# A change to a kernel

A Trainium2 kernel in raw Bass. Each change is traced through the code before it is run; then its result is given, and at the end why.

## The inputs

From the reference program:

~~~python
D_MODEL = 1024
BATCH = 1
SEQ = 256
DEPTH = 1
MIX_WIDTH = D_MODEL
N_MLSTM_HEADS = 4
MLSTM_HEAD_DIM = 128
MLSTM_WIDTH = N_MLSTM_HEADS * MLSTM_HEAD_DIM
N_SB_HEADS = 8
SB_HEAD_DIM = 64
SB_WIDTH = N_SB_HEADS * SB_HEAD_DIM
CONV_WIDTH = 4
MLSTM_CHUNK = 128
SB_BLOCK = 128
PROJ_WIDTH = 4 * MLSTM_WIDTH + 2 * N_MLSTM_HEADS + 3 * SB_WIDTH
PROJ_SPLITS = (2 * MLSTM_WIDTH, 3 * MLSTM_WIDTH, 4 * MLSTM_WIDTH,
               4 * MLSTM_WIDTH + N_MLSTM_HEADS, 4 * MLSTM_WIDTH + 2 * N_MLSTM_HEADS)
MEM_TOKENS = 256
N_XATTN_HEADS = 4
XATTN_HEAD_DIM = D_MODEL // N_XATTN_HEADS
PEER_HEADS = 8
PEER_N_KEYS = 128
PEER_N_EXPERTS = PEER_N_KEYS * PEER_N_KEYS
PEER_TOPK = 16
PEER_QUERY_DIM = 256
PEER_HALF = PEER_QUERY_DIM // 2
PEER_CHUNK = 128
EPS = 1e-6
DEPTH_2 = 2
N_META = 16
D_CONV = 512
CONV_A_WIDTH = 3
DN_HEADS = 4
DN_HEAD_DIM = 128
DN_DIM = DN_HEADS * DN_HEAD_DIM
DN_CONV_WIDTH = 4
DN_CHUNK = 64
D_MIX = D_CONV + DN_DIM
SWA_HEADS = 16
SWA_KV_HEADS = 4
def setup_inputs(seed=0):
    out = dict(first_inputs(seed))
    for name, value in second_inputs(seed + 1).items():
        if name != "x":
            out[name + "_2"] = value
    return out
def setup_inputs(seed=0):
    import zlib
    import numpy as np
    out = dict(_drawn_inputs(seed))
    spreads = {}
    factors = {'conv_b': 2.932,
     'igate_b': 64.0,
     'mlstm_norm_g': 3.519,
     'sb_norm_g': 3.438,
     'xattn_norm_g': 8.0,
     'mem_norm_g': 8.0,
     'ffn_norm_g': 7.608,
     'dn_norm_w_2': 3.315,
     'swa_q_norm_w_2': 8.0,
     'swa_k_norm_w_2': 8.0,
     'swa_sinks_2': 8.0}
    for name, (base, spread) in spreads.items():
        noise = np.random.default_rng([zlib.crc32(name.encode()), seed]).standard_normal(out[name].shape)
        drawn = base * np.exp(spread * noise) if base else spread * noise
        out[name] = __import__('jax').numpy.asarray(drawn.astype(out[name].dtype))
    for name, factor in factors.items():
        out[name] = (out[name] * factor).astype(out[name].dtype)
    return out
~~~

## The kernel

This version passes the check below. Parts that the changes do not touch are left out, as marked.

~~~python
from contextlib import ExitStack
import numpy as np
import concourse.bass as bass
from concourse import mybir
F32 = mybir.dt.float32
F32R = mybir.dt.float32r
U32 = mybir.dt.uint32
ALU = mybir.AluOpType
ACT = mybir.ActivationFunctionType
AX = mybir.AxisListType
P = 128
T1 = 256
T2 = 272
# ... lines 14 to 32 left out
    at, out = 0, {}
# ... lines 34 to 66 left out
        self.sems, self.marks, self.ends, self.e, self.sem, self.final = sems, {}, {}, None, None, False
# ... lines 68 to 71 left out
    def up(self, *key):
        assert self.marks.get(key, (self.sem,))[0] is self.sem
        self.n += 1
        self.marks[key] = (self.sem, self.n)
        self.ends[self.name] = (self.sem, self.n)
        return self.sem, 1
    def at(self, *key):
        return self.marks[key] if self.final else self.marks.get(key, (self.sem, 0))
    def now(self):
        return self.sem, self.n
    def end(self, name):
        return self.ends.get(name, (self.sem, 0)) if self.final else (self.sem, 0)
    def wait_ge(self, sem, value):
        if value and self.passed.get(sem.name, 0) < value:
            self.passed[sem.name] = value
            self.e.wait_ge(sem, value)
# ... lines 88 to 204 left out
def build(nc, d):
    top = ExitStack()
    with top:
        def sbuf(ctx, name, shape, dt=F32):
            return ctx.enter_context(nc.sbuf_tensor(name, shape, dt))
        def sem(name):
            return top.enter_context(nc.semaphore(name))
        T = Lane({s: sem(f"tensor_{s}") for s in STAGES})
        V = Lane({s: sem(f"vector_{s}") for s in STAGES})
        A = Lane({s: sem(f"scalar_{s}") for s in STAGES})
        G = Lane({s: sem(f"gpsimd_{s}") for s in STAGES})
        S = Lane({})
# ... lines 217 to 228 left out
        B = [top.enter_context(nc.psum_tensor(f"bank{i}", [P, 512], F32)) for i in range(8)]
# ... lines 230 to 232 left out
        with ExitStack() as ph:
            gains = [sbuf(ph, f"row{q}", [P, NC, T1]) for q in range(2)]
# ... lines 235 to 246 left out
        with ExitStack() as ph:
            vtok = sbuf(ph, "vtok", [P, 2, 512])
            og = sbuf(ph, "og", [P, 4, T1])
            qs = sbuf(ph, "qs", [P, 4, T1])
            ks = sbuf(ph, "ks", [P, 4, T1])
# ... lines 252 to 258 stand in the diff
        with ExitStack() as ph:
            qT = sbuf(ph, "qT", [P, 8, T1])
            O = [[sbuf(ph, f"o0{q}", [P, NC, P], F32R) for q in range(2)]]
# ... lines 262 to 266 left out
        with ExitStack() as ph:
# ... lines 268 to 272 left out
            with ExitStack() as two:
                O.append([sbuf(two, f"o1{q}", [P, NC, P], F32R) for q in range(2)])
# ... lines 275 to 302 left out
        with ExitStack() as ph:
            ain = sbuf(ph, "ain", [P, 2, 2 + T2])
            cva = sbuf(ph, "cva", [P, 2, T2])
            qkv = sbuf(ph, "qkv", [P, 12, T2])
# ... lines 307 to 318 stand in the diff
                                   for name, dims, sq in (("AT", [4], True), ("QKD", [4], True),
                                                          ("Qm", [2, 4], True), ("XX", [2, 4], True),
# ... lines 321 to 346 left out
        s_con = sem("con_loaded")
# ... lines 348 to 353 left out
        def C(name, lo=0, hi=None):
            at, n = CCOL[name]
            return con[:, at + lo:at + (n if hi is None else hi)]
# ... lines 357 to 359 left out
        ident = C("ident")
        eps = C("eps")
        SINK = vec[:, VCOL["sinks"][0]:VCOL["sinks"][0] + 16]
# ... lines 363 to 368 stand in the diff
                                 stop=(stop and k == len(pairs) - 1), skip_group_check=True)
            return ins
        def tr(out, in_, n):
            return T.e.transpose(out, in_, ident[0:n, 0:n])
        def copyA(out, in_):
            return A.e.activation(out, in_, ACT.Copy, bias=0.0, scale=1.0)
        def act(out, in_, func, bias=0.0, scale=1.0, accum=None):
            if accum is None:
                return A.e.activation(out, in_, func, bias=bias, scale=scale)
            return A.e.activation(out, in_, func, bias=bias, scale=scale, accum_out=accum)
        def stt(out, a, s, b, op0, op1):
            return V.e.scalar_tensor_tensor(out=out, in0=a, scalar=s, in1=b, op0=op0, op1=op1)
        def ts(out, a, s1, op0, s2=None, op1=None):
            if op1 is None:
                return V.e.tensor_scalar(out, a, s1, None, op0)
            return V.e.tensor_scalar(out, a, s1, s2, op0, op1)
# ... lines 385 to 416 left out
        def split_vector(n):
            w = slab(n)
            V.wait_ge(*A.at("whi", n))
            V.e.tensor_tensor(low(n), w, high(n).bitcast(F32), ALU.subtract).then_inc(*V.up("wlo", n))
# ... lines 421 to 424 left out
        def split_half_vector(i):
            hs = slice(1024 * i, 1024 * i + 1024)
            V.wait_ge(*A.at("whi", 0, i))
            V.e.tensor_tensor(low(0)[:, hs], slab(0)[:, hs], high(0)[:, hs].bitcast(F32), ALU.subtract).then_inc(*V.up("wlo", 0, i))
# ... lines 429 to 487 left out
        def proj_tok(name, i, j, lhs, block, last, ready):
# ... lines 489 to 498 left out
            if last:
                T.marks["slab", n] = T.now()
        def gain_scalar(key, src, g, width, hi, c):
            act(hi[:, c, 0:width], src[:, c, 0:width], ACT.Copy, scale=vcol(g, c)).then_inc(*A.up(key, "hi", c))
        def square_scalar(key, src, width, c, sq=sqT):
            act(sq[:, c, 0:width], src[:, c, 0:width], ACT.Square).then_inc(*A.up(key, "sq", c))
        def root_scalar(key, width, bank, rs=rsb):
            A.wait_ge(*T.at(key, "sum"))
            act(rs[:, 0:width], bank[:, 0:width], ACT.Sqrt, bias=eps).then_inc(*A.up(key, "root"))
        def gain_vector(key, src, g, width, split, c):
            hi, lo = split
            V.wait_ge(*A.at(key, "hi", c))
            stt(lo[:, c, 0:width], src[:, c, 0:width], vcol(g, c), hi[:, c, 0:width].bitcast(F32),
                ALU.mult, ALU.subtract).then_inc(*V.up(key, "lo", c))
        def norm_of_vector(key, width, rs=rsb):
            V.wait_ge(*A.at(key, "root"))
            V.e.reciprocal(rs[:, 0:width], rs[:, 0:width]).then_inc(*V.up(key, "rs"))
# ... lines 516 to 520 left out
        def squares_gpsimd(key, width, sq=sqT):
# ... lines 522 to 527 left out
        def sum_tensor(key, width, bank, sq=sqT):
            T.wait_ge(*G.at(key, "acc"))
            mm(bank[:, 0:width], [(C("o1024"), sq[:, 0, 0:width])]).then_inc(*T.up(key, "sum"))
        def columns_tensor(key, blocks, bank, rs=rsb):
            T.wait_ge(*V.at(key, "rs"))
            for n, (s, ln) in enumerate(blocks):
                ins = mm(bank[0:ln, 300 + n:301 + n], [(rs[0:1, s:s + ln], C("ones")[0:1, 0:1])])
            ins.then_inc(*T.up(key, "col"))
        def scaled_vector(to, bank, key, width, rs=rsb, np_=P):
            V.wait_ge(*V.at(key, "rs"))
            return V.e.tensor_tensor(to, bank, rs[0:np_, 0:width], ALU.mult)
        def gate_pair(g, c):
            return g[:, :, :, :].rearrange("p a c h -> p (a c h)")[:, 4 * c:4 * c + 36]
        def by_gate(x):
            return x.unsqueeze(1).unsqueeze(3).to_broadcast([P, 2, 8, 4])
# ... lines 543 to 549 stand in the diff
        def lstm_bufs(h):
            ea, ex = (t384[2 * h], t384[2 * h + 1]) if h < 3 else after_conv
# ... lines 552 to 555 left out
        def mix1_sync():
# ... lines 557 to 565 left out
            S.e.dma_start(con[:, HEAD:NCON], d["con"][:, HEAD:NCON]).then_inc(s_con, 16)
            S.e.dma_start(gates2[:, :, :, :], d["gates2"][:, :, :, :]).then_inc(s_con, 16)
# ... lines 568 to 570 left out
        def mix1_tensor():
# ... lines 572 to 601 left out
            T.wait_ge(*V.at("mrow"))
            T.wait_ge(s_con, 32)
# ... lines 604 to 625 left out
        def mlstm_tensor(h, s):
            ea, ex, b0, b1 = lstm_bufs(h)
            if s == 0:
# ... lines 629 to 631 left out
                    T.wait_ge(*V.at("ev", "w_in", 1, 1))
                if h == 2:
# ... lines 634 to 640 stand in the diff
                if h == 0:
                    T.wait_ge(*V.at("ccol"))
# ... lines 643 to 646 left out
            elif s == 7:
# ... lines 648 to 652 left out
                mm(None, [(vtok[:, 0, hc], ea[:, 0:T1], b0[:, 0:T1]), (vtok[:, 1, hc], ea[:, T1:384], b0[:, P:T1])])
                mm(None, [(C("ones"), ea[:, 0:T1], b0[:, T1:512]), (C("ones"), ea[:, T1:384], b0[:, T1 + P:512])]).then_inc(*T.up("lN", h))
            elif s == 14:
                T.wait_ge(*A.at("lsq", h))
                mm(b1[:, 0:T1], [(C("o128"), ea[:, 0:T1])]).then_inc(*T.up("lR", h))
        def mlstm_vector(h, s):
            ea, ex, b0, b1 = lstm_bufs(h)
            e0 = ex[:, 0:T1]
            if s == 2:
                V.wait_ge(*T.at("mb", h))
                V.wait_ge(*V.at("ccol"))
                V.wait_ge(*A.at("qk", 7))
                stt(ea[:, 0:T1], b0[:, 0:T1], ccol[:, 0, h:h + 1], NMI[:, 0:T1], ALU.add, ALU.add).then_inc(*V.up("t0", h))
            elif s == 3:
                stt(ea[:, T1:384], b0[:, P:T1], ccol[:, 1, h:h + 1], NMI[:, T1:384], ALU.add, ALU.add).then_inc(*V.up("t1", h))
# ... lines 668 to 671 left out
            elif s == 8:
                V.wait_ge(*T.at("lN", h))
                V.wait_ge(*A.at("tx", h))
                V.e.tensor_tensor(e0, b0[:, T1:512], e0, ALU.max).then_inc(*V.up("m0", h))
            elif s == 9:
                V.wait_ge(*V.at("m0", h))
                stt(e0, b0[:, T1:512], -1.0, e0, ALU.mult, ALU.max).then_inc(*V.up("m1", h))
            elif s == 10:
                V.wait_ge(*V.at("m1", h))
                V.e.reciprocal(e0, e0).then_inc(*V.up("m2", h))
# ... lines 682 to 685 left out
            elif s == 12:
                V.wait_ge(*V.at("m3", h))
                V.e.tensor_tensor(e0, b0[:, 0:T1], e0, ALU.mult).then_inc(*V.up("num", h))
            elif s == 16:
                V.wait_ge(*A.at("lroot", h))
                V.e.reciprocal(ea[:, 0:T1], ea[:, 0:T1]).then_inc(*V.up("rroot", h))
                V.wait_ge(*V.now())
                stt(mixed[:, h, :], e0, vcol("ml_g", h), ea[:, 0:T1], ALU.mult, ALU.mult).then_inc(*V.up("mix", h))
        def mlstm_scalar(h, s):
            ea, ex, b0, b1 = lstm_bufs(h)
# ... lines 696 to 698 left out
            elif s == 5:
                A.wait_ge(*V.at("t1", h))
                act(ex[:, 0:T1], b0[:, T1:2 * T1], ACT.Exp).then_inc(*A.up("tx", h))
# ... lines 702 to 704 left out
            elif s == 15:
                A.wait_ge(*T.at("lR", h))
                act(ea[:, 0:T1], b1[:, 0:T1], ACT.Sqrt, bias=eps).then_inc(*A.up("lroot", h))
        def stick_tensor(h, s):
            a, z, b, p, lo, hi = stick_bufs(h)
            if s == 0:
# ... lines 711 to 723 left out
                mm(b[:, T1:384], [(ks[lo:hi, p, P:T1], qs[lo:hi, p, P:T1])]).then_inc(*T.up("sS", h))
            elif s == 6:
                T.wait_ge(*V.at("sp", h))
                mm(None, [(C("ltri"), a[:, 0:T1], b[:, 0:T1]), (C("ones"), a[:, T1:384], b[:, P:T1])])
                mm(b[:, T1:384], [(C("ltri"), a[:, T1:384])]).then_inc(*T.up("sC", h))
# ... lines 729 to 734 left out
            elif s == 13 and h % 2:
                T.wait_ge(*A.at("ssq", h))
                mm(b[:, 0:T1], [(C("bd64"), z[:, 0:T1])]).then_inc(*T.up("sR", h))
        def stick_vector(h, s):
            a, z, b, p, lo, hi = stick_bufs(h)
# ... lines 740 to 756 left out
            elif s == 7:
                V.wait_ge(*T.at("sC", h))
                V.e.tensor_tensor(a[:, :], z[:, :], b[:, 0:384], ALU.subtract).then_inc(*V.up("sz", h))
            elif s == 15 and h % 2:
                V.wait_ge(*A.at("sroot", h))
                V.wait_ge(*T.at("lS", p))
                V.e.reciprocal(z[:, 0:T1], z[:, 0:T1]).then_inc(*V.up("sroot", h))
                V.wait_ge(*V.now())
                stt(mixed[:, 4 + p, :], qs[:, p, :], vcol("sb_g", p), z[:, 0:T1], ALU.mult, ALU.mult).then_inc(*V.up("mix", 4 + p))
        def stick_scalar(h, s):
            a, z, b, p, lo, hi = stick_bufs(h)
            if s == 3:
                A.wait_ge(*V.at("za", h))
                act(a[:, :], a[:, :], ACT.Exp, scale=-1.0).then_inc(*A.up("se", h))
            elif s == 4:
                A.wait_ge(*A.at("se", h))
                act(a[:, :], a[:, :], ACT.Ln, bias=1.0).then_inc(*A.up("sln", h))
# ... lines 774 to 776 left out
            elif s == 10:
                A.wait_ge(*T.at("sO", h))
                copyA(qs[lo:hi, p, :], b[lo:hi, 0:T1]).then_inc(*A.up("so", h))
# ... lines 780 to 784 left out
            elif s == 14 and h % 2:
                A.wait_ge(*T.at("sR", h))
                act(z[:, 0:T1], b[:, 0:T1], ACT.Sqrt, bias=eps).then_inc(*A.up("sroot", h))
# ... lines 788 to 805 left out
        def tap1_scalar(c):
# ... lines 807 to 811 left out
            act(cacc[:, k, :], pre[:, k, 3:3 + T1], ACT.Copy, scale=vcol("conv_w", 4 * c + 3)).then_inc(*A.up("tap1", c))
        def silu1_scalar(c):
            A.wait_ge(*V.at("cv", c, 2))
            act(qk[:, c, :], cacc[:, c % 2, :], ACT.Silu, bias=vcol("conv_b", c)).then_inc(*A.up("qk", c))
# ... lines 816 to 821 left out
        def values1_scalar(i):
            A.wait_ge(*V.at("n1", "col"))
            for j in range(2):
                A.wait_ge(*T.at("pj", "w_in", i, j))
                act(vtok[:, j, (i - 4) * 256:(i - 4) * 256 + 256], pbank("w_in", i, j)[:, 0:256], ACT.Copy,
                    scale=rcol[:, j:j + 1]).then_inc(*A.up("ev", "w_in", i, j))
# ... lines 828 to 834 left out
        def mix1_vector():
# ... lines 836 to 859 left out
            V.e.tensor_tensor(tmp, b[32:36, 0:T1], rsb[32:36, 0:T1], ALU.mult).then_inc(*V.up("gate_raw", 1))
            V.wait_ge(*V.now())
            ts(li, li, vcol("ib", 0, 4), ALU.add).then_inc(*V.up("gate_rows", 0))
            ts(tmp, tmp, vcol("fb", 0, 4), ALU.add).then_inc(*V.up("gate_rows", 1))
            V.wait_ge(*V.now())
            stt(MR, tmp, -1.0, tmp, ALU.mult, ALU.max).then_inc(*V.up("fabs"))
# ... lines 866 to 877 left out
            ts(lf, tmp, -1.0, ALU.mult, s2=0.0, op1=ALU.max).then_inc(*V.up("fneg"))
            V.wait_ge(*V.now())
            V.e.tensor_tensor(lf, lf, MR, ALU.add).then_inc(*V.up("lf"))
            V.wait_ge(*V.now())
            V.wait_ge(s_con, 32)
            V.e.tensor_tensor_scan(Bc, one1, lf, 0.0, ALU.mult, ALU.subtract).then_inc(*V.up("Bc"))
            V.wait_ge(*V.now())
            V.e.tensor_tensor(cc, li, Bc, ALU.subtract).then_inc(*V.up("cc"))
            V.wait_ge(*V.at("cc"))
# ... lines 887 to 895 stand in the diff
            V.e.tensor_copy(ccol[:, :, :].rearrange("p a b -> p (a b)"), B[3][:, 0:8]).then_inc(*V.up("ccol"))
            for x in MIX:
# ... lines 898 to 918 left out
                if name == "w_in" and i < 12:
                    V.wait_ge(*T.at("pj", name, i, j))
                    to = (qs if i < 10 else ks)[:, 2 * (i % 2) + j, :]
                    scaled_vector(to, pbank(name, i, j)[:, 0:T1], "n1", T1).then_inc(*V.up("ev", name, i, j))
# ... lines 923 to 925 left out
        def mix1_scalar():
# ... lines 927 to 950 left out
            act(MR, MR, ACT.Exp, scale=-1.0).then_inc(*A.up("fexp"))
            A.wait_ge(*A.now())
            act(MR, MR, ACT.Ln, bias=1.0).then_inc(*A.up("fln"))
# ... lines 954 to 966 left out
            for x in MIX:
# ... lines 968 to 990 left out
                if name == "w_in" and i > 11:
                    A.wait_ge(*T.at("pj", name, i, j))
                    act(vs[:, j, (i - 12) * 256:(i - 12) * 256 + 256], pbank(name, i, j)[:, 0:256], ACT.Copy,
                        scale=rcol[:, j:j + 1]).then_inc(*A.up("ev", name, i, j))
                elif name == "wkv" and i > 3:
                    A.wait_ge(*V.at("nm", "col"))
                    A.wait_ge(*T.at("pj", name, i, j))
                    act(vtm[:, j, (i - 4) * 256:(i - 4) * 256 + 256], pbank(name, i, j)[:, 0:256], ACT.Copy,
# ... lines 999 to 1006 stand in the diff
        UWAS = {(0, 1): ("xl", 0, 0), (1, 1): ("xl", 1, 0), (2, 1): ("ev", "wq", 3, 0), (3, 1): ("ev", "wq", 3, 1)}
# ... lines 1008 to 1031 left out
        def unit_vector(h, n, s):
# ... lines 1033 to 1037 left out
            elif s == 2:
                V.wait_ge(*V.at("xm", h, n))
                ts(q[:, 1:2], q[:, 0:1], -1.0 / 16.0, ALU.mult).then_inc(*V.up("xn", h, n))
            elif s == 4:
                V.wait_ge(*A.at("xe", h, n))
                V.e.reciprocal(q[:, 3:4], q[:, 2:3]).then_inc(*V.up("xr", h, n))
            elif s == 5:
                V.wait_ge(*V.at("xr", h, n))
                e = eb[h + 4 * n]
                ts(e[:, :], e[:, :], q[:, 3:4], ALU.mult).then_inc(*V.up("xp", h, n))
# ... lines 1048 to 1050 left out
            elif s == 10:
                V.wait_ge(*A.at("xh", h, n))
                hi, lo = O[n]
                cs = slice(2 * h, 2 * h + 2)
                V.e.tensor_tensor(lo[:, cs, :], b[:, 0:T1].rearrange("p (a t) -> p a t", a=2), hi[:, cs, :].bitcast(F32),
                                  ALU.subtract).then_inc(*V.up("xl", h, n))
        def unit_scalar(h, n, s):
            b = B[UBANK[h, n]]
            if s == 3:
                q = xst[:, 2 * h + n, :]
                A.wait_ge(*V.at("xn", h, n))
                act(eb[h + 4 * n][:, :], b[:, 0:T1], ACT.Exp, bias=q[:, 1:2], scale=1.0 / 16.0, accum=q[:, 2:3]).then_inc(*A.up("xe", h, n))
# ... lines 1063 to 1067 left out
        def xat_tensor_item(x):
# ... lines 1069 to 1073 left out
            elif what == "nxs":
                T.wait_ge(*G.at("nx", "acc"))
                mm(B[2][:, 0:T1], [(C("o1024"), sqT[:, 0, 0:T1])]).then_inc(*T.up("nx", "sum"))
# ... lines 1077 to 1134 left out
        def xat_vector_item(x):
            what = x[0]
            if what == "mixp":
                c = x[1]
                V.wait_ge(*A.at("mixhi", c))
                V.e.tensor_tensor(MM[1][:, c, :], mixed[:, c, :], MM[0][:, c, :].bitcast(F32), ALU.subtract).then_inc(*V.up("mixlo", c))
# ... lines 1141 to 1155 left out
            elif what == "xg":
# ... lines 1157 to 1164 left out
                to = htok[:, n, half * 512:half * 512 + 512]
# ... lines 1166 to 1471 left out
        def peer_scalar_item(x):
            if x[0] == "parts":
                ahead(N_PQ + x[1], split_scalar)
            elif x[0] == "scp":
                h = x[1]
                A.wait_ge(*T.at("sc", h))
                for n in range(2):
                    act(sc[:, n, 2 * h:2 * h + 2, :].rearrange("p a b -> p (a b)"), B[2 + h % 2][:, n * 256:n * 256 + 256],
                        ACT.Copy, scale=rcol[:, n:n + 1]).then_inc(*A.up("sc", n, h))
# ... lines 1481 to 1489 left out
            elif x[0] == "v":
# ... lines 1491 to 1495 left out
                act(a_, a_, ACT.Gelu, scale=rcol[:, n:n + 1]).then_inc(*A.up("gelu", q))
                A.wait_ge(*A.at("gelu", q))
                A.wait_ge(*V.at("gat", n, e_ // 16))
                act(a_, a_, ACT.Copy, scale=gat[:, n, e_ // 16, e_ % 16:e_ % 16 + 1]).then_inc(*A.up("act", q))
# ... lines 1500 to 1502 left out
                act(dg[q % NDG][:, :], ident, ACT.Copy, scale=acts[:, n, e_:e_ + 1]).then_inc(*A.up("diag", q))
# ... lines 1504 to 1604 left out
        def fin_vector():
            V.stage("fin")
            for c in range(NC):
                V.wait_ge(*A.at("an0", "hi", c))
                stt(HH[1][:, c, 144:T2], XR[:, c, P:T1], gfa[:, c:c + 1], HH[0][:, c, 144:T2].bitcast(F32),
                    ALU.mult, ALU.subtract).then_inc(*V.up("an0", "lo", c))
# ... lines 1611 to 1613 left out
        def fin_scalar():
            A.stage("fin")
            for half in range(2):
                A.wait_ge(*V.at("peer_x", 1, half))
                for c in range(4 * half, 4 * half + 4):
                    act(HH[0][:, c, 144:T2], XR[:, c, P:T1], ACT.Copy, scale=gfa[:, c:c + 1]).then_inc(*A.up("an0", "hi", c))
# ... lines 1620 to 1625 left out
            act(rsb[:, 16:T2], B[3][:, 16:T2], ACT.Sqrt, bias=gfa[:, 8:9]).then_inc(*A.up("an0", "root_x"))
            act(rsb[:, 0:16], B[3][:, 0:16], ACT.Sqrt, bias=eps).then_inc(*A.up("an0", "root"))
            act(rsf, B[2][:, 16:T2], ACT.Sqrt, bias=eps).then_inc(*A.up("nf", "root"))
# ... lines 1629 to 1631 left out
        NL = [[i for i, q in enumerate(LEVELS) if q < ln] for _, ln in CHUNKS]
        CSTEPS = [9 + 4 * (len(x) - 1) for x in NL]
# ... lines 1634 to 1639 stand in the diff
        CBANK = [(B[6], B[7]), (B[2], B[3]), (B[4], B[5])]
        RBANK = [(None, B[3], B[4], B[5]), (B[6], B[7], B[2], B[3]), (B[4], B[5], None, B[6])]
# ... lines 1642 to 1653 left out
        def an_sums_tensor():
            T.wait_ge(*A.at("an0", "sq", 1))
            mm(B[2][:, 144:T2], [(C("o1024"), SQL[:, c, :]) for c in range(NC)])
            mm(B[3][:, 144:T2], [(gf2(c), SQL[:, c, :]) for c in range(NC)]).then_inc(*T.up("an0", "sum"))
        def mix2_tensor():
# ... lines 1659 to 1670 left out
            for x in MIX2:
# ... lines 1672 to 1677 left out
                elif x[0] == "dcols":
                    T.wait_ge(*V.at("decay", 2))
                    T.wait_ge(*A.at("nf", "root"))
                    for ci, (s, ln) in enumerate(CHUNKS):
                        ins = mm(B[3][0:ln, 4 * ci:4 * ci + 4], [(bd[:, s:s + ln], ident[0:4, 0:4])])
# ... lines 1683 to 1692 left out
        def out2_tensor(i, j):
# ... lines 1694 to 1702 left out
            if j == 3:
                T.marks["slab", n] = T.now()
# ... lines 1705 to 1712 left out
        def part2_vector(c):
            V.wait_ge(*A.at("m2hi", c))
            V.e.tensor_tensor(HH[1][:, c, :], sqT[:, c, :], HH[0][:, c, :].bitcast(F32), ALU.subtract).then_inc(*V.up("m2lo", c))
        def delta_tensor(what, h, s):
            if what == "unit":
                q, sq = h, (bbt, kbe)[h]
                bs, bb = B[2 + 3 * q], (B[3 + 3 * q], B[4 + 3 * q])
                if s == 1:
                    T.wait_ge(*A.at("nf", "root"))
                    T.wait_ge(*A.at("usq", q, 3))
                    mm(bs[0:4, 0:T2], [(C("selc", 4 * k, 4 * k + 4), sq[:, k, :]) for k in range(4)]).then_inc(*T.up("usum", q))
                elif 4 <= s <= 7:
                    k = s - 4
                    if k == 0:
                        T.wait_ge(*V.at("urs", q))
                        T.wait_ge(*V.at("dcols", 2))
                        T.wait_ge(*V.at("dtb"))
# ... lines 1730 to 1763 stand in the diff
                    x = qkv[:, base + k, :]
                    stt(x, x, float(128 ** -0.5) if q == 0 else 1.0, B[3 + 3 * q + k % 2][:, 0:T2], ALU.mult, ALU.mult).then_inc(*V.up("unit", q, k))
            elif what == "be" and s == 1:
                b = B[(6, 7, 2, 3)[h]][:, 0:T2]
                V.wait_ge(*T.at("be", h))
                V.wait_ge(*V.at("unit", 1, h))
                V.e.tensor_tensor(kbt[:, h, :], qkv[:, 4 + h, :], b, ALU.mult).then_inc(*V.up("tk", h))
                V.wait_ge(*A.at("qkv", 8 + h))
                v_ = qkv[:, 8 + h, :]
# ... lines 1773 to 1779 stand in the diff
                o_ = kbt[:, k, :]
                stt(o_, o_, vcol("dn_g", 0), B[2 + k][:, 0:T2], ALU.mult, ALU.mult).then_inc(*V.up("on", k))
# ... lines 1782 to 1784 left out
        def delta_scalar(what, h, s):
            if what == "unit":
                q = h
                if s == 0 and q == 1:
                    unit_squares(1)
# ... lines 1790 to 1796 stand in the diff
                A.wait_ge(*T.at("usum", 0))
                copyA(bbt[:, h, :], b).then_inc(*A.up("tb", h))
                act(ebT[:, h, :], b, ACT.Exp).then_inc(*A.up("tx2", h))
            elif what == "out" and s == 0:
                A.wait_ge(*A.at("o", 2))
# ... lines 1802 to 1808 stand in the diff
            Q4, X4, Y4 = Qm[ci], XX[ci], Yb[ci]
            X, XT = X4[:, 0, :, :], X4[:, 1, :, :]
            def at(b, h):
                return b[0:ln, h * ln:h * ln + ln]
            if s == 1:
                T.wait_ge(*V.at("tv", 3))
                T.wait_ge(*A.at("tx2", 3))
                for h in range(4):
                    ins = mm(at(b0, h), [(qkv[:, 4 + h, w], kbt[:, h, w])])
# ... lines 1818 to 1822 left out
            elif s == 5:
                T.wait_ge(*V.at("XT", ci, 0))
                if ci:
                    for h in range(4):
                        for r in HALVES:
                            ins = mm(b0[r, 64 * h:64 * h + 64], [(XT[r, h, 0:64], ident[r, r])])
                else:
                    for h in range(4):
                        ins = tr(at(b0, h), XT[:, h, :], ln)
                ins.then_inc(*T.up("trX", ci))
            elif ci and 7 <= s < CSTEPS[ci] - 6:
# ... lines 1834 to 1841 left out
                elif k == 2:
                    T.wait_ge(*A.at("Y", ci, l))
                    for h in range(4):
                        for r in HALVES:
                            ins = mm(b0[r, 64 * h:64 * h + 64], [(Y4[r, h, 0:64], XT[r, h, 0:64])])
# ... lines 1847 to 1889 left out
        def chunk_vector(ci, s):
# ... lines 1891 to 1894 left out
            if s == 0:
                for h in range(4):
                    V.wait_ge(*A.at("tb", h))
                    stt(A4[:, h, :], bbt[0:ln, h, w], cols[0:ln, ci, 0, h:h + 1], NMI[0:ln, 0:ln], ALU.subtract, ALU.add).then_inc(*V.up("dm", ci, h))
            elif s == 1 and ci < 2:
                V.e.tensor_tensor(el[0:ln, ci, 0, :], bbt[0:ln, :, s0 + ln - 1], cols[0:ln, ci, 0, :], ALU.subtract).then_inc(*V.up("el", ci))
            elif s == 3:
# ... lines 1902 to 1904 left out
                if ci:
                    for i, r in enumerate(HALVES):
                        V.e.tensor_tensor(X[r, :, 64:P], heads(b0, ln)[r, :, r], A4[r, :, r], ALU.mult).then_inc(*V.up("td", ci, i))
                    up, lo = HALVES
                    V.wait_ge(*V.at("tqk", ci))
                    V.e.tensor_tensor(A4[up, :, lo], heads(b0, ln)[up, :, lo], A4[up, :, lo], ALU.mult).then_inc(*V.up("ta", ci))
                else:
                    V.wait_ge(*V.now())
                    V.e.tensor_tensor(A4[:, :, :], heads(b0, ln), A4[:, :, :], ALU.mult).then_inc(*V.up("ta", ci))
            elif s == 4 and ci:
# ... lines 1915 to 1917 left out
                V.e.tensor_tensor(XT[:, :, 0:64], wide(C("id64")), Q4[:, 0, :, 0:64], ALU.subtract).then_inc(*V.up("XT", ci, 0))
            elif s == 4:
# ... lines 1920 to 1922 left out
                V.e.tensor_tensor(XT, wide(ident[0:ln, 0:ln]), Q4[:, 0, :, :], ALU.subtract).then_inc(*V.up("XT", ci, 0))
            elif 7 <= s < CSTEPS[ci] - 2:
                l, k = 1 + (s - 7) // 4, (s - 7) % 4
                if k == 3 and ci and l == 6:
                    V.wait_ge(*T.at("YX", ci, 6))
                    ts(XT[HALVES[0], :, 64:P], packed(b0)[HALVES[0], :, :], -1.0, ALU.mult).then_inc(*V.up("XT", ci, 6))
                elif k == 3 and ci:
                    V.wait_ge(*T.at("XY", ci, l))
                    V.e.tensor_tensor(X[:, :, 0:64], X[:, :, 0:64], packed(b1), ALU.subtract).then_inc(*V.up("X", ci, l))
                    V.e.tensor_tensor(XT[:, :, 0:64], XT[:, :, 0:64], packed(b0), ALU.subtract).then_inc(*V.up("XT", ci, l))
                elif k == 3:
                    V.wait_ge(*T.at("YX", ci, l))
                    if l + 1 in NL[ci]:
                        V.wait_ge(*T.at("XY", ci, l))
                        V.e.tensor_tensor(X, X, heads(b1, ln), ALU.subtract).then_inc(*V.up("X", ci, l))
                    V.e.tensor_tensor(XT, XT, heads(b0, ln), ALU.subtract).then_inc(*V.up("XT", ci, l))
# ... lines 1939 to 1945 left out
        def chunk_scalar(ci, s):
# ... lines 1947 to 1953 left out
            elif s == 6:
                A.wait_ge(*T.at("trX", ci))
                if ci:
                    copyA(XX[ci][:, 0, :, 0:64], packed(b0)).then_inc(*A.up("X", ci))
                else:
                    copyA(XX[ci][:, 0, :, :], heads(b0, ln)).then_inc(*A.up("X", ci))
# ... lines 1960 to 2077 left out
        def tap2_scalar(i, j):
# ... lines 2079 to 2083 left out
            act(cacc2[:, k, :], pre2[:, k, 3:3 + T2], ACT.Copy, scale=vcol("dn_conv", 4 * c + 3)).then_inc(*A.up("tap2", c))
# ... lines 2085 to 2087 left out
        def side2_vector(i, j):
# ... lines 2089 to 2100 left out
            else:
# ... lines 2102 to 2108 left out
                elif part == 1:
# ... lines 2110 to 2112 left out
                    ts(cva[:, k, :], ain[:, k, 2:2 + T2], vcol("conv_a", 3 * c + 2), ALU.mult).then_inc(*V.up("ca0", c))
# ... lines 2114 to 2141 left out
        def mix2_vector():
# ... lines 2143 to 2155 left out
            V.wait_ge(*G.at("rows_zero"))
            scaled_vector(be, B[6][0:4, 0:T2], "an0", T2, np_=4).then_inc(*V.up("be_raw"))
            V.e.tensor_tensor(tmp2, B[6][32:36, 0:T2], rsb[32:36, 0:T2], ALU.mult).then_inc(*V.up("dt_raw"))
            V.wait_ge(*V.now())
            ts(tmp2, tmp2, vcol("dtb", 0, 4), ALU.add).then_inc(*V.up("dtb"))
            V.wait_ge(*V.now())
            stt(gg, tmp2, -1.0, tmp2, ALU.mult, ALU.max).then_inc(*V.up("dabs"))
# ... lines 2163 to 2215 left out
        def decay_vector():
            V.wait_ge(*A.at("dln"))
            stt(sp_, tmp2, 0.0, gg, ALU.max, ALU.add).then_inc(*V.up("dsp"))
            V.wait_ge(*V.now())
            V.wait_ge(*A.at("alog"))
            ts(gg, sp_, ea4, ALU.mult, s2=-1.0, op1=ALU.mult).then_inc(*V.up("gg"))
# ... lines 2222 to 2227 stand in the diff
                V.e.reciprocal(rsf, rsf).then_inc(*V.up("nf", "rs"))
                V.wait_ge(*V.now())
# ... lines 2230 to 2235 left out
        def mix2_scalar():
# ... lines 2237 to 2241 left out
            act(be, be, ACT.Sigmoid).then_inc(*A.up("beta"))
            A.wait_ge(*V.at("dabs"))
            act(gg, gg, ACT.Exp, scale=-1.0).then_inc(*A.up("dexp"))
            act(ea4, vcol("alog", 0, 4), ACT.Exp).then_inc(*A.up("alog"))
            A.wait_ge(*A.at("dexp"))
            act(gg, gg, ACT.Ln, bias=1.0).then_inc(*A.up("dln"))
# ... lines 2248 to 2284 left out
            square_scalar("fn0", xT, T2, c)
        def mix2_gpsimd():
# ... lines 2287 to 2294 stand in the diff
                    G.wait_ge(*A.at("tx2", 3))
                    G.wait_ge(*T.at("usum", 1))
# ... lines 2297 to 2343 left out
        def ffn_vector(l):
# ... lines 2345 to 2358 left out
            def low(c):
                V.wait_ge(*A.at("ahi", l, c))
                V.e.tensor_tensor(actT[1][:, c, 0:nt], ga[:, c % 3, 0:nt], actT[0][:, c, 0:nt].bitcast(F32), ALU.subtract).then_inc(*V.up("alo", l, c))
# ... lines 2362 to 2397 left out
        def ffn_scalar(l):
# ... lines 2399 to 2408 left out
            for c in range(22):
# ... lines 2410 to 2420 left out
                act(ga[:, s, 0:nt], gp[:, s, 2 + at - lo:2 + T2 - lo], ACT.Copy, scale=vcol(f"fc{l}", 3 * c + 2)).then_inc(*A.up("gin", l, c))
# ... lines 2422 to 2447 left out
        def ob(it):
# ... lines 2449 to 2451 left out
        def k_sum_tensor(c):
# ... lines 2453 to 2455 left out
            mm(B[2][0:4, 0:T2], [(C("selq", 16 * c, 16 * c + 4), tw[c][:, :])], c == 0, c == 1).then_inc(*T.up("rsum2", "k", c))
# ... lines 2457 to 2733 left out
        def swa_vector():
# ... lines 2735 to 2738 left out
            for x in SWA:
# ... lines 2740 to 2757 left out
                elif x[0] == "kn" and x[1] == "rcp":
                    V.wait_ge(*A.at("rroot2", "k"))
                    V.e.reciprocal(nk_[0:4, :], nk_[0:4, :]).then_inc(*V.up("rrow", "k"))
# ... lines 2761 to 2781 left out
        def swa_scalar():
            A.stage("swa")
            A.wait_ge(*T.at("pj", "dn0", 15))
            for x in SWA:
# ... lines 2786 to 2791 left out
                if x[0] == "pj" and x[1] == "sv":
# ... lines 2793 to 2796 left out
                    act(vt2[0:ln, n, :], pbank("sv", i, n)[0:ln, 0:256], ACT.Copy,
                        scale=rcol[0:ln, n:n + 1]).then_inc(*A.up("ev", "sv", i, n))
# ... lines 2799 to 2802 left out
                elif x[0] == "kn" and x[1] == "root":
                    A.wait_ge(*T.at("rsum2", "k", 1))
                    A.wait_ge(*G.at("nk_zero"))
                    act(nk_[0:4, :], B[2][0:4, 0:T2], ACT.Sqrt, bias=eps[0:4, :], scale=1.0 / 64).then_inc(*A.up("rroot2", "k"))
# ... lines 2807 to 2888 left out
def constants():
    c = np.zeros((P, NCON), np.float32)
    def put(name, a):
        at, n = CCOL[name]
        c[0:a.shape[0], at:at + n] = a
    i = np.arange(P)
    put("ident", np.eye(P))
    put("o1024", np.full((P, P), 1.0 / 1024))
    put("o128", np.full((P, P), 1.0 / 128))
    put("bd64", (i[:, None] // 64 == i[None, :] // 64) / 64.0)
    put("ltri", (i[:, None] >= i[None, :]) * 1.0)
    put("ones", np.ones((P, P)))
    z = np.zeros((P, P))
    inc = np.where(i[:, None] <= i[None, :], 0.0, NEG)
    stc = np.where(i[:, None] < i[None, :], 0.0, NEG)
# ... lines 2904 to 2913 stand in the diff
    put("id64", (j == k) * 1.0)
    m16 = np.zeros((P, 16))
    cur = np.where(i[None, :] <= i[:, None], 0.0, NEG)
    prev = np.where(i[None, :] > i[:, None], 0.0, NEG)
    put("mb1", np.concatenate([m16, prev, cur], 1))
    put("mb0", np.concatenate([m16, cur], 1))
    put("mbm", cur[0:16, 0:16])
    put("one272", np.ones((P, 272)))
    put("eps", np.full((P, 1), EPS))
    put("selc", np.broadcast_to(np.eye(4).reshape(1, 16), (P, 16)))
    sq = np.zeros((P, 8, 16))
    for q in range(8):
        sq[0:64, q, 2 * q] = sq[64:P, q, 2 * q + 1] = 1.0
    put("selq", sq.reshape(P, 128))
    return c
def pack(w, n, kc, f):
    return np.ascontiguousarray(w.reshape(kc, P, n, f).transpose(2, 1, 0, 3).reshape(n, P, kc * f))
def cols_of(a):
    a = a.reshape(a.shape[0] // P, P, -1)
    return a.transpose(1, 0, 2).reshape(P, -1)
def kernel(**inputs):
# ... lines 2935 to 2939 left out
    vec = np.zeros((P, NVEC), np.float32)
    def put(name, x):
        at, n = VCOL[name]
        vec[0:x.shape[0], at:at + n] = x
    for name, src in (("mix_g", "mix_norm_g"), ("xat_g", "xattn_norm_g"), ("mem_g", "mem_norm_g"), ("ffn_g", "ffn_norm_g"),
                      ("conv_b", "conv_b"), ("ml_g", "mlstm_norm_g"), ("sb_g", "sb_norm_g"), ("dn_g", "dn_norm_w_2")):
        put(name, cols_of(a[src][0]))
    put("fin_g", cols_of(a["final_norm_g"]))
    put("conv_w", cols_of(a["conv_w"][0].T))
    for l in range(2):
        put(f"an{l}", cols_of(a["attn_norm_w_2"][l]))
        put(f"fn{l}", cols_of(a["ffn_norm_w_2"][l]))
        put(f"fc{l}", cols_of(a["ffn_conv_w_2"][l].T))
    put("conv_a", cols_of(a["conv_a_w_2"][0].T))
    put("dn_conv", cols_of(a["dn_conv_w_2"][0].T))
    put("sq_g", cols_of(np.concatenate([a["swa_q_norm_w_2"][0]] * 2)))
# ... lines 2956 to 3002 left out
~~~

## The check

Each version is built for the chip and then run in the instruction-level simulator with its race detector on. The run must end, and the outputs must be finite and agree with the reference within bounds. A version can fail by a data race, a semaphore race, a deadlock, NaN or inf, wrong values, a read of memory that it has not written, or a refusal by the build. The simulator fills memory that was never written with NaN and refuses most reads of bytes that still belong to an earlier tile.

## Change 1, to the kernel above

~~~diff
--- before.py
+++ after.py
@@ -252,7 +252,9 @@
             vs = sbuf(ph, "vs", [P, 2, 512])
             pre = sbuf(ph, "pre", [P, 2, 3 + T1])
             cacc = sbuf(ph, "cacc", [P, 2, T1])
-            rows = sbuf(ph, "rows", [P, 8, T1])
+            rows = sbuf(ph, "rows", [P, 6, T1])
+            mrow = sbuf(ph, "mrow", [P, 2, T1], F32R)
+            sel1 = sbuf(ph, "sel1", [P, 512], F32R)
             ccol = sbuf(ph, "ccol", [P, 2, 4])
             t384 = [sbuf(ph, f"t384_{i}", [P, 384]) for i in range(8)]
         mixed = qk
@@ -307,12 +309,14 @@
             pre2 = sbuf(ph, "pre2", [P, 2, 3 + T2])
             cacc2 = sbuf(ph, "cacc2", [P, 2, T2])
             rows2 = sbuf(ph, "rows2", [P, 5, T2])
+            rows3 = sbuf(ph, "rows3", [P, 2, T2], F32R)
+            sel2 = sbuf(ph, "sel2", [P, 512], F32R)
             cols = sbuf(ph, "cols", [P, 3, 5, 4])
             bbt = sbuf(ph, "bbt", [P, 4, T2])
             ebT = sbuf(ph, "ebT", [P, 4, T2])
             kbt = sbuf(ph, "kbt", [P, 4, T2])
             kbe = sbuf(ph, "kbe", [P, 4, T2])
-            nrm = sbuf(ph, "nrm", [P, 2, T2])
+            nrm = sbuf(ph, "nrm", [P, 2, T2], F32R)
             el = sbuf(ph, "el", [P, 3, 2, 4])
             AT, QKD, Qm, XX, Yb = ([sbuf(ph, f"{name}{ci}", [ln] + dims + [ln if sq else P])
                                     for ci, (_, ln) in enumerate(CHUNKS)]
@@ -363,6 +367,12 @@
         NMI, NMS = C("nmi"), C("nms")
         def bsel(h):
             return C("sel", h * P, h * P + P)
+        def bselr(selr, h):
+            return selr[:, h * P:h * P + P]
+        def two_terms(key, to, row):
+            V.e.tensor_copy(to[0:4], row).then_inc(*V.up(key, "hi"))
+            V.wait_ge(*V.now())
+            V.e.tensor_tensor(to[32:36], row, to[0:4].bitcast(F32), ALU.subtract).then_inc(*V.up(key, "two"))
         def mm(out, pairs, start=True, stop=True):
             for k, pr in enumerate(pairs):
                 ins = T.e.matmul(pr[2] if len(pr) > 2 else out, pr[0], pr[1], start=(start and k == 0),
@@ -543,7 +553,7 @@
         MIX = order_of(MIX_ORDER)
         TB = [(0, 128), (128, 128)]
         li, lf, Bc, cc, tmp, MR = (rows[0:4, i, :] for i in range(6))
-        mrow = rows[:, 6:8, :]
+        mrow2 = mrow
         one1 = C("one272")[0:4, 0:T1]
         rsm = memT[:, 0, :]
         after_conv = [x[:, :, :].rearrange("p a t -> p (a t)")[:, 0:384] for x in (cacc, pre)]
@@ -634,7 +644,8 @@
                     T.wait_ge(*A.at("ev", "w_in", 4, 1))
                 if h == 3:
                     T.wait_ge(*V.at("num", 0))
-                mm(b0[:, :], [(bsel(h), mrow.rearrange("p a t -> p (a t)"))]).then_inc(*T.up("mb", h))
+                T.wait_ge(*G.at("selr"))
+                mm(b0[:, :], [(bselr(sel1, h), mrow2[:, :, :].rearrange("p a t -> p (a t)"))]).then_inc(*T.up("mb", h))
             elif s == 1:
                 T.wait_ge(*A.at("qk", h))
                 T.wait_ge(*A.at("qk", 4 + h))
@@ -887,9 +898,13 @@
             V.e.tensor_tensor_scan(tmp, one1, cc, 0.0, ALU.mult, ALU.max).then_inc(*V.up("cmax"))
             V.wait_ge(*V.now())
             V.wait_ge(*G.at("mrow_zero"))
-            ts(rows[0:4, 6, :], tmp, -1.0, ALU.mult).then_inc(*V.up("mrow0"))
+            ts(lf, tmp, -1.0, ALU.mult).then_inc(*V.up("mrow0"))
             V.wait_ge(*V.now())
-            V.e.tensor_tensor(rows[0:4, 7, :], rows[0:4, 6, :], Bc, ALU.subtract).then_inc(*V.up("mrow"))
+            V.e.tensor_tensor(MR, lf, Bc, ALU.subtract).then_inc(*V.up("mrow1"))
+            two_terms("mrow0", mrow2[:, 0, :], lf)
+            V.wait_ge(*V.at("mrow1"))
+            two_terms("mrow1", mrow2[:, 1, :], MR)
+            V.marks["mrow",] = V.now()
             ahead(PLACE["w_in", 6], split_vector)
             outs1_vector(7)
             V.wait_ge(*T.at("ccol"))
@@ -999,8 +1014,10 @@
                         scale=rcol[:, 2 + j:3 + j]).then_inc(*A.up("ev", name, i, j))
         def mix1_gpsimd():
             G.stage("mix1")
-            G.e.memset(mrow, 0.0).then_inc(*G.up("mrow_zero"))
+            G.e.memset(mrow[:, :, :].bitcast(F32), 0.0).then_inc(*G.up("mrow_zero"))
             squares_gpsimd("n1", T1)
+            G.wait_ge(s_con, 32)
+            G.e.tensor_copy(sel1[:, :], C("sel")).then_inc(*G.up("selr"))
             squares_gpsimd("nm", T1)
         XAT = order_of(XAT_ORDER)
         UBANK = {(0, 0): 2, (1, 0): 3, (2, 0): 6, (3, 0): 7, (0, 1): 2, (1, 1): 3, (2, 1): 0, (3, 1): 1}
@@ -1634,6 +1651,9 @@
         MIX2 = order_of(MIX2_ORDER)
         be, gg, bd, tmp2, sp_ = (rows2[0:4, i, :] for i in range(5))
         nrm4 = nrm[0:4, :, :]
+        nrm2 = nrm
+        root4 = (gg, tmp2)
+        beta2, decay2 = (rows3[:, i, :] for i in range(2))
         ea4 = cols[0:4, 0, 4, 0:1]
         LV = C("lvl").rearrange("p (l i) -> p l i", l=6)
         HALVES = (slice(0, 64), slice(64, P))
@@ -1730,34 +1750,41 @@
                         T.wait_ge(*A.at("beta"))
                     if k > 1:
                         T.wait_ge(*V.at("unit", q, k - 2))
-                    mm(bb[k % 2][:, 0:T2], [(bsel(k), nrm[:, q, :])]).then_inc(*T.up("ub", q, k))
+                    mm(bb[k % 2][:, 0:T2], [(bselr(sel2, k), nrm2[:, q, :])]).then_inc(*T.up("ub", q, k))
             elif what == "bd" and s == 0:
                 if h in (1, 2):
                     T.wait_ge(*V.at("unit", 0, h + 1))
                 else:
                     T.wait_ge(*A.at("uroot", h // 3))
-                T.wait_ge(*V.at("decay", 2))
-                mm(B[2 + h][:, 0:T2], [(bsel(h), rows2[:, 2, :])]).then_inc(*T.up("bd", h))
+                T.wait_ge(*V.at("decay2", "two"))
+                mm(B[2 + h][:, 0:T2], [(bselr(sel2, h), decay2)]).then_inc(*T.up("bd", h))
             elif what == "be" and s == 0:
                 if h < 2:
                     T.wait_ge(*V.at("unit", 1, h + 2))
                 else:
                     T.wait_ge(*A.at("tx2", h - 2))
-                T.wait_ge(*A.at("beta"))
-                mm(B[(6, 7, 2, 3)[h]][:, 0:T2], [(bsel(h), rows2[:, 0, :])]).then_inc(*T.up("be", h))
+                T.wait_ge(*V.at("beta2", "two"))
+                mm(B[(6, 7, 2, 3)[h]][:, 0:T2], [(bselr(sel2, h), beta2)]).then_inc(*T.up("be", h))
             elif what == "out" and s == 1:
                 T.wait_ge(*A.at("osq"))
                 mm(B[7][0:4, 0:T2], [(C("selc", 4 * k, 4 * k + 4), kbe[:, k, :]) for k in range(4)]).then_inc(*T.up("osum"))
             elif what == "out" and 4 <= s <= 7:
                 k = s - 4
                 T.wait_ge(*V.at("ors"))
-                mm(B[2 + k][:, 0:T2], [(bsel(k), nrm[:, 0, :])]).then_inc(*T.up("ob", k))
+                mm(B[2 + k][:, 0:T2], [(bselr(sel2, k), nrm2[:, 0, :])]).then_inc(*T.up("ob", k))
+        def root_two(q, *key):
+            V.e.reciprocal(sp_, root4[q]).then_inc(*V.up("rcp", *key))
+            V.wait_ge(*V.now())
+            V.e.tensor_copy(nrm2[0:4, q, :], sp_).then_inc(*V.up("rhi", *key))
+            V.wait_ge(*V.now())
+            V.e.tensor_tensor(nrm2[32:36, q, :], sp_, nrm2[0:4, q, :].bitcast(F32), ALU.subtract).then_inc(*V.up("rlo", *key))
         def delta_vector(what, h, s):
             if what == "unit":
                 q, base = h, (0, 4)[h]
                 if s == 3:
                     V.wait_ge(*A.at("uroot", q))
-                    V.e.reciprocal(nrm4[:, q, :], nrm4[:, q, :]).then_inc(*V.up("urs", q))
+                    root_two(q, "u", q)
+                    V.marks["urs", q] = V.now()
                 elif s > 4:
                     k = s - 5
                     V.wait_ge(*T.at("ub", q, k))
@@ -1773,7 +1800,8 @@
                 V.e.tensor_tensor(v_, v_, b, ALU.mult).then_inc(*V.up("tv", h))
             elif what == "out" and s == 3:
                 V.wait_ge(*A.at("oroot"))
-                V.e.reciprocal(nrm4[:, 0, :], nrm4[:, 0, :]).then_inc(*V.up("ors"))
+                root_two(0, "o")
+                V.marks["ors",] = V.now()
             elif what == "out" and s > 4:
                 k = s - 5
                 V.wait_ge(*T.at("ob", k))
@@ -1790,7 +1818,8 @@
                 elif s == 2:
                     A.wait_ge(*T.at("usum", q))
                     A.wait_ge(*G.at("nrm_zero"))
-                    act(nrm4[:, q, :], B[2 + 3 * q][0:4, 0:T2], ACT.Sqrt, bias=eps[0:4, :]).then_inc(*A.up("uroot", q))
+                    A.wait_ge(*V.at("decay", 2))
+                    act(root4[q], B[2 + 3 * q][0:4, 0:T2], ACT.Sqrt, bias=eps[0:4, :]).then_inc(*A.up("uroot", q))
             elif what == "bd" and s == 1:
                 b = B[2 + h][:, 0:T2]
                 A.wait_ge(*T.at("bd", h))
@@ -1802,7 +1831,7 @@
                 act(kbe[:, :, :], kbt[:, :, :], ACT.Square).then_inc(*A.up("osq"))
             elif what == "out" and s == 2:
                 A.wait_ge(*T.at("osum"))
-                act(nrm4[:, 0, :], B[7][0:4, 0:T2], ACT.Sqrt, bias=eps[0:4, :], scale=1.0 / 128).then_inc(*A.up("oroot"))
+                act(root4[0], B[7][0:4, 0:T2], ACT.Sqrt, bias=eps[0:4, :], scale=1.0 / 128).then_inc(*A.up("oroot"))
         def chunk_tensor(ci, s):
             (s0, ln), (b0, b1) = CHUNKS[ci], CBANK[ci]
             w = slice(s0, s0 + ln)
@@ -2222,6 +2251,10 @@
             V.wait_ge(*V.now())
             for ci, (s, ln) in enumerate(CHUNKS):
                 V.e.tensor_tensor_scan(bd[:, s:s + ln], C("one272")[0:4, 0:ln], gg[:, s:s + ln], 0.0, ALU.mult, ALU.add).then_inc(*V.up("decay", ci))
+            V.wait_ge(*A.at("beta"))
+            two_terms("beta2", beta2, be)
+            V.wait_ge(*V.at("decay", 2))
+            two_terms("decay2", decay2, bd)
         def final_norm_vector(c):
             if c == 0:
                 V.wait_ge(*A.at("nf", "root"))
@@ -2287,8 +2320,9 @@
             G.stage("mix2")
             G.wait_ge(*T.at("an0", "sum"))
             G.wait_ge(*V.at("gates2_f"))
-            G.e.memset(rows2[:, :, :], 0.0).then_inc(*G.up("rows_zero"))
-            G.e.memset(nrm[:, :, :], 0.0).then_inc(*G.up("nrm_zero"))
+            G.e.tensor_copy(sel2[:, :], C("sel")).then_inc(*G.up("sel2"))
+            G.e.memset(rows3[:, :, :].bitcast(F32), 0.0).then_inc(*G.up("rows_zero"))
+            G.e.memset(nrm[:, :, :].bitcast(F32), 0.0).then_inc(*G.up("nrm_zero"))
             for x in MIX2:
                 if x[0] == "kbe":
                     G.wait_ge(*V.at("tk", 3))
@@ -2904,10 +2938,10 @@
     put("nmi", np.concatenate([inc, z, inc], 1))
     put("nms", np.concatenate([stc, z, stc], 1))
     put("iota", np.broadcast_to(np.arange(16.0), (P, 16)))
-    sel = np.zeros((4, 4, P))
+    sel = np.zeros((36, 4, P))
     for h in range(4):
-        sel[h, h, :] = 1.0
-    put("sel", sel.reshape(4, 512))
+        sel[h, h, :] = sel[32 + h, h, :] = 1.0
+    put("sel", sel.reshape(36, 512))
     k, j = i[:, None] % 64, i[None, 0:64]
     lv = [((j // (2 * q) == k // (2 * q)) & (j // q % 2 == 1) & (k // q % 2 == 0)) * 1.0 for q in LEVELS[0:6]]
     put("lvl", np.concatenate(lv, 1))
~~~

### Trace

1. Hunks in order.
- Phase mix1: `rows` goes from 8 to 6 planes; `mrow` [P,2,T1] F32R and `sel1` [P,512] F32R are new.
- Phase mix2: `rows3` [P,2,T2] and `sel2` [P,512] are new; `nrm` becomes F32R.
- Helpers `bselr` and `two_terms`.
- `mrow2` is an alias of `mrow`.
- Matmul "mb" uses `sel1`/`mrow2` and waits `G.at("selr")`.
- `mix1_vector`: -max goes to `lf`, then `MR`, then two splits and a hand-set mark `("mrow",)`.
- `mix1_gpsimd`: memset through F32, a wait for `s_con` at 32, copy into `sel1`.
- `nrm2`, `root4 = (gg, tmp2)`, `beta2`, `decay2`.
- `delta_tensor`: "ub", "bd", "be", "ob" go to F32R.
- `root_two` replaces in-place reciprocals; marks `urs` and `ors` are hand-set.
- `delta_scalar`: roots go to `root4`, with a new wait for `decay 2`.
- `decay_vector` gains two splits.
- `mix2_gpsimd`: copy into `sel2`, memset of `rows3` in place of `rows2`.
- Constant `sel` grows to 36 rows.

2. Space. Mix1: rows -2048 B, mrow +2048 B, sel1 +2048 B per partition, net +2 KiB. Mix2: rows3 2·272·4 = 2176 B plus sel2 2048 B, about +4.1 KiB. The other tensors are partly left out, so no total can be formed. The shift also moves `ccol` and `t384` by 2 KiB against whatever other phases put there; those lines are not printed and stay an unresolved risk.

3. Arithmetic of the split. `sel[h,h,:] = sel[32+h,h,:] = 1.0`, so the matmul returns row h plus row 32+h. `two_terms` puts the rounded value in rows 0..3 and the residual `row - hi` in 32..35. The remaining rows come from memset zero, and `con` is zero in rows 36..127 because `c = np.zeros((P, NCON))`. The weights 1.0 are exact, so the sum is close to full fp32. Two terms suffice even for large gate sums.

4. Operands of `two_terms`. The subtract reads `row` (partition 0) and `to[0:4]` (partition 0) and writes partition 32. Both SBUF inputs start in one quadrant, so the hang that the Trainium skill describes for a vector instruction with inputs in different quadrants cannot be armed here. An output in another quadrant is legal by shape. `V.wait_ge(*V.now())` stands between the copy and the subtract, so the read after write is covered.

5. Mix1 vector chain. Is `lf` still needed when overwritten? Its last printed reader is the scan into `Bc`, followed by `V.wait_ge(*V.now())`. `MR` was last read by `tensor_tensor(lf, lf, MR, ...)`, also waited. `ts(lf, tmp, -1.0)` is waited before `MR = lf - Bc`. The split of `lf` follows a wait covering it; the split of `MR` waits `V.at("mrow1")`. The mark `("mrow",)` is set to `V.now()`, the count of the last residual, and `T.wait_ge(*V.at("mrow"))` meets exactly that key. The wait for `mrow_zero` stays ahead of all writes to `mrow`. In order.

6. Who writes `sel1` before "mb"? GpSimd's copy, increment `selr`, and `T.wait_ge(*G.at("selr"))` is just above the matmul. Its source is `con`; GpSimd waits `s_con` at 32, the sum of the two DMAs of 16, so a partial value cannot pass. Whether `sel` lies after HEAD is not printed, but the old tensor reads of it came after the same `s_con` wait. Could this wait deadlock? The sync engine issues those loads in `mix1_sync` itself; the visible lines show no dependence on "nm" squares, which are the only GpSimd work delayed.

7. Who waits for `sel2`? No line names it. Is it a race? GpSimd issues copy, memset `rows3`, memset `nrm`, each +1 on the stage semaphore. The vector engine waits `G.at("rows_zero")`, count 2 if these are the first two increments. Could `rows_zero` and `nrm_zero` supply 2 without the copy? Consecutive Pool instructions are not a barrier between cores, the Trainium skill says, yet each core starts the next instruction only after its share of the former, and completion needs all eight cores; so the copy completes before a later memset does. Count 2 therefore includes `sel2`. "ub" waits `urs`, which the vector engine increments after its `rows_zero` wait. "bd" and "be" wait `decay2`/`beta2`, also later in that queue. Closed through the vector engine.

8. `rows2` is no longer zeroed. Which reads covered all 128 partitions? `rows2[:, 2, :]` and `rows2[:, 0, :]`, both replaced by `decay2` and `beta2`. `dcols` reads `bd`, which is `rows2[0:4]`, with `ident[0:4, 0:4]`. No printed read of unwritten rows remains.

9. `nrm`. GpSimd zeroes it; the scalar engine waits `nrm_zero` before `uroot`; the vector engine waits `uroot` before writing `nrm2`. All 128 partitions are then defined for "ub". For "ob", plane 0 is rewritten in `root_two(0, "o")`; the reads of plane 0 by "ub" were each waited by the vector engine through `T.at("ub", q, k)`. Closed.

10. `root4` overwrites `gg` and `tmp2`. `gg` is read by the decay scans, `tmp2` by `dsp`; the new `A.wait_ge(*V.at("decay", 2))` covers both. `sp_` was read by `ts(gg, sp_, ...)`, earlier on the vector queue and waited. In "out", `gg` is rewritten after `osum`, long after the first reciprocal that fed "ub". No race.

11. Does the wait for `decay 2` close a cycle? `decay_vector` needs `dln`, `alog` and `beta`, all issued by the scalar engine at the head of `mix2_scalar`. Tensor "ub" already needed `dcols 2`, which needs `decay 2`. The place of the `decay_vector` call against unit steps 2 and 3 is left out; a cycle would need it later than the norm step, which nothing printed shows.

12. Matmul legality. Both operands are F32R, N is 512 or 272, and each output fits one 2 KiB bank. The memsets write zeros through a F32 bitcast. The Trainium skill does not say whether a builder asks for a rounding producer there; this stays a small risk.

13. Weighing. No certain fault is found. The riskiest new access is the tensor read of `sel2`, closed by `V.wait_ge(*G.at("rows_zero"))`. What remains is unprinted: phase overlap after the shift, the MIX2 order and space. The forecast is a pass.

Verdict before the run: it passes the check (chance of passing: 70 in 100).

### Result

The version failed with a data race.

~~~text
RaceCondition: Single-core race (core 0)
WRITE(rows2) without proper synchronization with prior op READ(rows2) which is DVE instruction #1455, but this WRITE is only synchronized with DVE instructions through #1454.
Prior Instruction I-2612 : DVE TensorTensor wait:S[vector_mix2]>=65 out=[dt.float32r@nrm_set+17408:[[544, 4], [1, 272]]] in=[dt.float32@rows2_set+1088:[[1360, 4], [1, 272]], dt.float32@nrm_set:[[544, 4], [1, 272]]] op=AluOpType.subtract  update:S[vector_mix2]++1
Current Instruction I-2614 : DVE Reciprocal wait:S[scalar_mix2]>=38 out=[dt.float32@rows2_set+1088:[[1360, 4], [1, 272]]] in=[dt.float32@rows2_set+816:[[1360, 4], [1, 272]]]  update:S[vector_mix2]++1
~~~

## Trying a fix

The current instruction is the Reciprocal: it reads `rows2_set+816`, plane 3 (`tmp2`, 816 = 3·272), and writes `+1088`, plane 4, `sp_`. So it opens `root_two(1, "u", 1)`. The prior one is the last subtract of `root_two(0, "u", 0)`: it reads `sp_` and writes `nrm` at 17408 = 32·544, partition 32, plane 0. That subtract waits `vector_mix2` at 65, which covers the copy before it but not itself. The Reciprocal waits only `scalar_mix2` at 38, the root. Program order alone does not protect the shared scratch that the change brought in; the old reciprocals worked in place on separate planes. Step 10 checked only the older reader of `sp_`. A repair can wait for the preceding subtract; `V.wait_ge(*V.now())` at the head of `root_two` serves all three calls, "out" included.

~~~diff
--- before.py
+++ after.py
@@ -1774,4 +1774,5 @@
                 mm(B[2 + k][:, 0:T2], [(bselr(sel2, k), nrm2[:, 0, :])]).then_inc(*T.up("ob", k))
         def root_two(q, *key):
+            V.wait_ge(*V.now())
             V.e.reciprocal(sp_, root4[q]).then_inc(*V.up("rcp", *key))
             V.wait_ge(*V.now())
~~~

At the second call `V.now()` is the count reached by the first call's subtract, so the reciprocal can overwrite `sp_` only after that read has finished. The wait adds no increment, shifts no mark and uses no space; it concerns only earlier vector work, so it closes no cycle. `two_terms` reuses no scratch. What remains is a fault that this race hid: later F32R matmuls, the reuse of `gg` in "out", or values. A pass is more likely than not. Chance of passing: 83 in 100.

The patched version passed the check.

The run confirms that the added wait clears the reported race and that no other fault stops the check; the patched version was not run on a chip. At the second call it is the order needed; at the other two it may hold the reciprocal behind earlier vector work. "worked in place on separate planes" holds for the unit calls only: "out" reused plane 0. No other printed place shows the missing wait; the left-out lines cannot be judged.

## Why change 1 failed

The deciding rule comes from the message: the vector engine's queue order alone does not count as ordering a write after a read; here a completed wait or an explicit drain must cover the read. Before the change, the two unit calls needed no such wait, since `nrm4[:, q, :]` gave each its own plane. The shared `sp_` removed that separation.

On a chip (not run) harm is unlikely. In the Trainium skill's model of held Vector instructions, the subtract leaves the last SBUF output in quadrant 1; the reciprocal outputs to quadrant 0, so it starts only after every earlier Vector instruction has finished. That page calls this a model without vendor documentation; the checker does not use it to order these two instructions.

The trace in hindsight. Step 10 went wrong: it ended with "No race" without running `root_two` for `q` = 0 and then `q` = 1. Step 9 followed the outputs in `nrm2`, whose planes differ between those two calls, but not the scratch, which they share. The printed helper shows the gap: `V.wait_ge(*V.now())` occurs twice for three instructions, nothing follows the subtract, and the caller's only wait is `A.at("uroot", q)`. A wait for `T.at("ub", 0, k)` would cover the read indirectly, but no printed line puts one before `root_two(1, "u", 1)`.

Step 13's "No certain fault is found" rests on that gap. The byte counts in step 2 recount correctly, and step 4's same-quadrant inputs hold.

To carry over. When an in-place operation becomes a helper with one shared scratch row, run two consecutive calls by hand and look for the wait that orders the first call's last read before the second call's first write, even on one engine.
